# A change to a kernel

A Trainium2 kernel in Tile for eight cores. Each change is traced through the code before it is run; then its result is given, and at the end why.

## The inputs

From the reference program:

~~~python
D_MODEL = 2048
BATCH = 1
SEQ = 256
DEPTH = 2
CTX_LEN = 256
GRID_W = 64
EPS = 1e-6
SHORT_CONV = 3
A_DK = 128
A_DV = 128
A_HEADS = D_MODEL // 128
A_QK = A_HEADS * A_DK
A_WIDTH = A_HEADS * A_DV
DN_CHUNK = 64
B_WIDTH = D_MODEL
C_WIDTH = D_MODEL
C_GROUPS = D_MODEL // 128
C_CHUNK = 128
D_WIDTH = D_MODEL
D_GROUPS = 4
D_GW = D_WIDTH // D_GROUPS
POOL_RADII = (1, 2, 4, 8)
N_EVEN = (DEPTH + 1) // 2
N_ODD = DEPTH // 2
QKV_W = 2 * A_QK + A_WIDTH
EVEN_SPLITS = (QKV_W, QKV_W + A_WIDTH, QKV_W + A_WIDTH + 4 * A_HEADS,
               QKV_W + A_WIDTH + 4 * A_HEADS + B_WIDTH,
               QKV_W + A_WIDTH + 4 * A_HEADS + 2 * B_WIDTH,
               QKV_W + A_WIDTH + 4 * A_HEADS + 3 * B_WIDTH)
EVEN_COLS = QKV_W + A_WIDTH + 4 * A_HEADS + 4 * B_WIDTH
ODD_SPLITS = (2 * C_WIDTH, 3 * C_WIDTH, 3 * C_WIDTH + D_WIDTH)
ODD_COLS = 3 * C_WIDTH + 2 * D_WIDTH
kernel_name = 'hybrid_deltanet_shortconv_chunkmlp_pool_prefix_dit'
~~~

The reference program's inputs, by name, type and shape, before any split over the cores:

~~~text
x: bfloat16 [1, 256, 2048]
c: bfloat16 [1, 2048]
ctx: bfloat16 [1, 256, 2048]
c_ctx: bfloat16 [2048]
ada_w: bfloat16 [2, 2048, 6144]
ada_b: bfloat16 [2, 6144]
norm_w: bfloat16 [2, 2048]
e_w_in: bfloat16 [1, 2048, 16448]
e_conv_qkv: bfloat16 [1, 3, 6144]
e_a_log: bfloat16 [1, 2, 16]
e_dt_bias: bfloat16 [1, 2, 16]
e_head_norm: bfloat16 [1, 128]
e_conv_b: bfloat16 [1, 3, 2048]
e_w_out: bfloat16 [1, 4096, 2048]
o_w_in: bfloat16 [1, 2048, 10240]
o_ln_w: bfloat16 [1, 2048]
o_ln_b: bfloat16 [1, 2048]
o_w_s: bfloat16 [1, 16, 128, 128]
o_b_s: bfloat16 [1, 16, 128]
o_pool_w: bfloat16 [1, 4, 512, 512]
o_pool_scale: bfloat16 [1, 2048]
o_w_out: bfloat16 [1, 4096, 2048]
final_norm_w: bfloat16 [2048]
~~~

## The kernel

This version passes the check below. Parts that the changes do not touch are left out, as marked.

~~~python
import numpy as np
import ml_dtypes
import concourse.bass as bass
from concourse import mybir
BF = mybir.dt.bfloat16
F32 = mybir.dt.float32
ALU = mybir.AluOpType
ACT = mybir.ActivationFunctionType
AX = mybir.AxisListType
EPS = 1e-6
G8 = [list(range(8))]
RADII = (1, 2, 4, 8)
def dbg(*a):
    pass
def input_shard_spec():
    s = ("core_a", "core_b", "hbm")
    return {
        "e_w_out": (None, None, s),
        "o_w_out": (None, None, s),
        "norm_w": (None, s),
        "final_norm_w": (s,),
        "o_pool_scale": (None, s),
# ... lines 23 to 28 left out
def make_consts():
# ... lines 30 to 32 left out
    same = half[:, None] == half[None, :]
# ... lines 34 to 44 left out
    for par in (0, 1):
        fwd = (half == par)[:, None]
        ok = np.where(fwd, i >= j, i <= j)
        m.append(np.where(ok, 0.0, -1e30))
    c["mneg"] = np.concatenate([m[0], m[0], m[1], m[1]], axis=1)
    for b in (1, 2, 4, 8, 16, 32):
        off = (j // (2 * b) == i // (2 * b)) & (j // b != i // b)
        c["lv%d" % b] = -2.0 * off
    c["ones"] = np.ones((128, 128))
    return c
def kernel(tc, ins, outs):
    nc = tc.nc
    V, A, P, T = nc.vector, nc.scalar, nc.gpsimd, nc.tensor
    import contextlib
    es = contextlib.ExitStack()
    with es:
        sb = es.enter_context(tc.tile_pool(name="sb", bufs=1))
        pp = es.enter_context(tc.tile_pool(name="pp", bufs=1, space=bass.MemoryType.PSUM))
        gd = contextlib.ExitStack()
        pre = contextlib.ExitStack()
        cur = [sb]
        def tl(shape, dt, name, tag=None, bufs=1, pool=None):
            return (pool or cur[0]).tile(shape, dt, name=name, tag=tag or name, bufs=bufs)
        SLOT = {"ada0_0": 0, "ada0_1": 1, "w_k": 3, "w_v": 4, "w_q": 5, "ada0_2": 6, "ada1_0": 7, "ada1_1": 0, "ada1_2": 1, "w_cg": 2,
                "w_hb": 3, "w_bg": 4, "w_zb": 5, "w_za": 6, "wo01": 7, "wo00": 0, "w_vo": 1, "w_po0": 2, "w_po1": 3, "w_zd": 4, "w_uo": 5,
                "w_zc": 6, "wo11": 7, "wo10": 0}
        def w8(name, ncol=256):
            return sb.tile([128, 16, ncol], BF, name=name, tag="W8_%d" % SLOT[name])
        def ps(tag="m", bufs=5, dt=F32):
            n = 512 if dt == F32 else 1024
            return pp.tile([128, n], dt, name="ps_" + tag, tag="ps_" + tag, bufs=bufs)
        def w(shape, dt, tag, bufs=2):
            return cur[0].tile(shape, dt, name=tag, tag=tag, bufs=bufs)
        lab = [""]
        pl = {}
        def rec(i_):
            pl.setdefault(lab[0], []).append(i_)
            return i_
        def mm(*a, **k):
            return rec(T.matmul(*a, **k))
        def tr(*a, **k):
            return rec(T.transpose(*a, **k))
        mh = tl([128, 1], F32, "mh")
        V.memset(mh[:], -0.5)
        def rpow(ap):
            return P.tensor_tensor(ap, ap, mh[0:ap.shape[0], :].to_broadcast(list(ap.shape)), ALU.pow)
# ... lines 91 to 95 left out
        def after(a, b, sync=True):
            cls = mybir.DependencyClass.Sync if sync else mybir.DependencyClass.NoSync
            tc.add_manual_dep(a.ins, b.ins.name, mybir.DependencyInfo(cls, mybir.DependencyReason.DATA), reason="load order")
        def bulk(out, in_):
            i_ = dma(out=out, in_=in_)
            if bulkq:
                after(i_, bulkq[-1], False)
            if len(bulkq) >= 3:
                after(i_, bulkq[-3])
            bulkq.append(i_)
            return i_
        own = pid * 256
# ... lines 108 to 114 left out
        off, n = {}, 0
        for k_ in names:
            off[k_] = (n, cm[k_].shape[1])
            n += cm[k_].shape[1]
        nf = off["id64"][0] + 64
        carr = np.concatenate([np.asarray(cm[k_], np.float32) for k_ in names], axis=1).astype(ml_dtypes.bfloat16)
        cd = nc.inline_tensor(carr, name="consts_bf")
        cb = tl([128, n], BF, "cb")
# ... lines 123 to 133 left out
        xo_ = sb.tile([64, 2048], BF, name="xown", tag="W8_2")
# ... lines 135 to 138 left out
        def load_x(i):
            src = ins["x"][0] if i < 2 else ins["ctx"][0]
            return dma(out=xs[i], in_=src[(i % 2) * 128:(i % 2) * 128 + 128, :])
# ... lines 142 to 146 left out
        def C(name):
            o, ww = off[name]
            return cb[:, o:o + ww]
        def CF(name):
            o, ww = off[name]
            return cf[:, o:o + ww]
# ... lines 153 to 177 left out
        W = {}
        def load_w(name, src, coff, ncol=256, pieces=2):
            t_ = w8("w_" + name) if ncol == 256 else tl([128, 16, ncol], BF, "w_" + name)
            for hf in range(pieces):
                kk = 16 // pieces
                bulk(out=t_[:, hf * kk:hf * kk + kk, :], in_=src[:, hf * kk:hf * kk + kk, coff])
            W[name] = t_
        def transpose_rows(src, name, pool=None):
            pt = ps("m", dt=BF)
            tr(pt[:, 0:64], src[:], C("ident")[0:64, 0:64])
            o = tl([128, 64], F32, name, pool=pool)
            V.tensor_copy(o[:], pt[:, 0:64])
            return o
        vc = transpose_rows(vrc, "vc")
        cur[0] = pre.enter_context(tc.tile_pool(name="pre", bufs=1))
# ... lines 193 to 199 left out
        def mod_mm(out, wt, hh, ncol):
            for k in range(16):
                mm(out, lhsT=wt[:, k, hh * 128:hh * 128 + 128], rhs=cT[:, :, 0:ncol, k], start=(k == 0), stop=(k == 15))
        v0 = transpose_rows(vr0, "v0", sb)
        def mod_g(out, wt, hh, ncol):
            for k in range(16):
                mm(out, lhsT=wt[:, k, hh * 128:hh * 128 + 128], rhs=cT[:, :, 0:ncol, k], start=(k == 0), stop=(k == 15))
                if k % 8 == 7:
                    yield
        pay0 = tl([128, 2, 4], F32, "pay0", pool=sb)
        pm = ps("m")
# ... lines 211 to 218 left out
        payi = V.scalar_tensor_tensor(pay0[:, :, 0:2], ms_[:, 2:4, 0:2], 1.0, v0[:, 44:46].unsqueeze(2).to_broadcast([128, 2, 2]), ALU.add, ALU.mult)
        mods = tl([128, 8, 8], F32, "mods", pool=sb)
        with tc.collective(replica_groups=G8, shared_outs=[mods[:]], sems=1) as cc:
            inc = cc.remote_dma_broadcast_einops(mods[:], pay0[:].rearrange("p a b -> p (a b)"), remote_sem=cc.sems[0], repeat="R p f -> S p R f")
            cc.wait_inc(cc.sems[0], inc, acquire=[mods[:]])
        wab = tl([128, 16, 64], BF, "w_ab")
        after(load_x(3), payi)
        after(dma(out=wab[:], in_=win[:, :, 8192:8256]), payi)
        vr1 = tl([64, 128], BF, "vr1")
        V.memset(vr1[:], 0.0)
# ... lines 229 to 236 left out
        for hf in (0, 1):
            after(bulk(out=wk[:, hf * 8:hf * 8 + 8, :], in_=win[:, hf * 8:hf * 8 + 8, bass.ds(own + offs["k"], 256)]), payi)
        W["k"] = wk
        load_w("v", win, bass.ds(own + offs["v"], 256))
# ... lines 241 to 245 left out
        junk2 = tl([128, 2048], BF, "junk2")
        x32 = tl([64, 2048], F32, "x32")
        for i in (4, 0, 1, 2, 3):
            xi, np_ = (xo_[:], 64) if i == 4 else (xs[i], 128)
# ... lines 250 to 255 left out
            if i != 4:
                after(p1_, p2_, False)
            p2_ = rpow(rc_)
            if i == 4:
                A.activation(x32[:], xi, ACT.Copy, scale=rc_)
            else:
                V.tensor_scalar(xi, xi, rc_, None, ALU.mult)
        onesf = tl([128, 128], F32, "onesf", pool=sb)
        V.memset(onesf[:], 1.0)
        md = mods[:].rearrange("p r (h c) -> p (r h) c", h=2)
        def h_cols(ks):
            for k in ks:
                pt = ps("m", dt=BF) if k % 3 else ps("acc", 2, BF)
                for i in range(4):
                    tr(pt[:, i * 128:i * 128 + 128], xs[i][:, k * 128:k * 128 + 128], C("ident"))
                for s_ in (0, 1):
                    o_ = hT[k][:, s_ * 256:s_ * 256 + 256]
                    if s_ == 0 or k % 4 == 3:
                        V.tensor_scalar(o_, pt[:, s_ * 256:s_ * 256 + 256], md[:, k, s_:s_ + 1], md[:, k, 2 + s_:3 + s_], ALU.mult, ALU.add)
                    else:
                        A.activation(o_, pt[:, s_ * 256:s_ * 256 + 256], ACT.Identity, scale=md[:, k, s_:s_ + 1], bias=md[:, k, 2 + s_:3 + s_])
        pwm = ps("o", 1)
        def warm(label, n_):
            l_, lab[0] = lab[0], label
            for _ in range(n_):
                mm(pwm[:, 0:nf], lhsT=C("ident"), rhs=cb[:, 0:nf], start=True, stop=True)
            lab[0] = l_
        warm("w0", 20)
        warm("w1", 8)
        warm("w2", 5)
        h32 = tl([128, 16, 64], F32, "h32")
        lab[0] = "x32"
        for q in (0, 1):
            pt = ps("m")
            for kk in range(8):
                tr(pt[:, kk * 64:kk * 64 + 64], x32[:, (q * 8 + kk) * 128:(q * 8 + kk) * 128 + 128], CF("ident")[0:64, 0:64])
            hv = h32[:, q * 8:q * 8 + 8, :].rearrange("p k (s t) -> p k s t", s=2)
            V.tensor_tensor(hv, pt[:].rearrange("p (k s t) -> p k s t", k=8, s=2), md[:, q * 8:q * 8 + 8, 0:2].unsqueeze(3).to_broadcast([128, 8, 2, 32]), ALU.mult)
# ... lines 294 to 297 left out
        for k in range(16):
            if k % 8 == 0:
                lab[0] = "hT%d" % (k // 8)
                h_cols(range(k // 8 * 3, k // 8 * 3 + 3))
                if k == 0:
                    lab[0] = "v1"
                    v1 = transpose_rows(vr1, "v1", sb)
                lab[0] = "pab%d" % (k // 8)
            mm(pab[0:64, 0:64], lhsT=wab32[:, k, :], rhs=h32[:, k, :], start=(k == 0), stop=(k == 15))
        pay_ab = tl([128, 64], F32, "pay_ab", pool=sb)
        V.memset(pay_ab[:], 0.0)
        abi = V.tensor_scalar(pay_ab[0:64, :], pab[0:64, 0:64], v1[0:64, 27:28], None, ALU.add)
        def gather(src, shape, dt, name, tag=None, bufs=1, pool=None):
            g = (pool or sb).tile([128, 8] + shape, dt, name=name, tag=tag or name, bufs=bufs)
            nd = "abc"[:len(shape)]
            pat = "R p %s -> S p R %s" % (" ".join(nd), " ".join(nd))
            with tc.collective(replica_groups=G8, shared_outs=[g[:]], sems=1) as cc:
                inc_ = cc.remote_dma_broadcast_einops(g[:], src, remote_sem=cc.sems[0], repeat=pat)
                cc.wait_inc(cc.sems[0], inc_, acquire=[g[:]])
            return g
# ... lines 318 to 323 left out
        AB = gather(pay_ab[:], [64], F32, "AB")
        lab[0] = "hT2"
        h_cols(range(6, 16))
        lab[0] = "pc"
        pc = ps("m")
        pcv = pc[:, 0:8].rearrange("p (n c) -> p n c", n=2)
        alog = tl([64, 64], F32, "alog", pool=sb)
        V.tensor_copy(alog[:], v1[0:64, 28:29].to_broadcast([64, 64]))
        for par in (0, 1):
            for d in (0, 1):
                hf = par if d == 0 else 1 - par
                mm(pcv[hf * 64:hf * 64 + 64, par, :], lhsT=alog[:], rhs=selt[:, d * 4:d * 4 + 4], start=True, stop=True)
        coef = tl([128, 2, 4], F32, "coef", pool=sb)
        A.activation(coef[:].rearrange("p a b -> p (a b)"), pc[:, 0:8], ACT.Exp)
        ncoef = tl([128, 2, 4], F32, "ncoef", pool=sb)
        V.tensor_scalar(ncoef[:], coef[:], -1.0, None, ALU.mult)
# ... lines 340 to 342 left out
        cur[0] = gd.enter_context(tc.tile_pool(name="gd", bufs=1, reuse_waits="tile"))
        vrec, arec = [], []
        def inproj(wt, cols, ntok, tag="acc", bufs=2):
            p_ = ps(tag, bufs)
            m_ = cols.stop - cols.start
            for k in range(16):
                mm(p_[0:m_, 0:ntok], lhsT=wt[:, k, cols], rhs=hT[k][:, 0:ntok], start=(k == 0), stop=(k == 15))
                if k % 4 == 3:
                    yield
            return p_
        def run(g):
            try:
                while True:
                    next(g)
            except StopIteration as e_:
                return e_.value
        def conv3(src, ntok, taps, tag, eng=V):
            acc = w([128, ntok], F32, tag)
            A.activation(acc[:], src[:, 0:ntok], ACT.Copy, scale=taps[1])
            segs = [(0, 4, 64)] + ([(256, 1, 256)] if ntok == 512 else [])
            for o_, r_, l_ in segs:
                sv = src[:, o_:o_ + r_ * l_].rearrange("p (r l) -> p r l", r=r_)
                av = acc[:, o_:o_ + r_ * l_].rearrange("p (r l) -> p r l", r=r_)
                vrec.append(eng.scalar_tensor_tensor(av[:, :, 1:], sv[:, :, :-1], taps[0], av[:, :, 1:], ALU.mult, ALU.add))
                eng.scalar_tensor_tensor(av[:, :, :-1], sv[:, :, 1:], taps[2], av[:, :, :-1], ALU.mult, ALU.add)
            return acc
        def conv3p(src, ntok, taps, tag):
            acc = tl([128, ntok], F32, tag, "vts")
            arec.append(A.activation(acc[:], src[:, 0:ntok], ACT.Copy, scale=taps[1]))
            sh_ = [tl([128, ntok], F32, "csh%d" % q, ("AT", "kts")[q]) for q in (0, 1)]
            for q in (0, 1):
                A.activation(sh_[q][:], src[:, 0:ntok], ACT.Copy, scale=taps[2 * q])
            for o_, r_, l_ in [(0, 4, 64)] + ([(256, 1, 256)] if ntok == 512 else []):
                av, s0, s1 = [t_[:, o_:o_ + r_ * l_].rearrange("p (r l) -> p r l", r=r_) for t_ in (acc, sh_[0], sh_[1])]
                P.tensor_tensor(av[:, :, 1:], s0[:, :, :-1], av[:, :, 1:], ALU.add)
                P.tensor_tensor(av[:, :, :-1], s1[:, :, 1:], av[:, :, :-1], ALU.add)
            return acc
        def silu2(out, src, ntok, tag):
            t_ = w([128, ntok], F32, tag, 1)
            A.activation(t_[:], src, ACT.Tanh, scale=0.5)
            vrec.append(V.scalar_tensor_tensor(out, t_[:], 1.0, src, ALU.add, ALU.mult))
        def project(nm, idx, h, ntok):
            p_ = yield from inproj(W[nm], slice(h * 128, h * 128 + 128), ntok)
            taps = [v1[:, jt * 6 + idx * 2 + h:jt * 6 + idx * 2 + h + 1] for jt in range(3)]
            acc = conv3p(p_, ntok, taps, "caccp") if nm == "v" else conv3(p_, ntok, taps, "cacc%d" % ntok)
            s2 = tl([128, ntok], BF, "s2%s%d" % (nm, h))
            silu2(s2[:], acc[:], ntok, "cth%d" % ntok)
            return s2
        def inv_norm(srcs, ntok, scale, name):
            nt = ntok // 128
            pq = ps("m")
            rn = tl([128, 2, nt], F32, name)
            for h in (0, 1):
                sq = w([128, ntok], BF, "sq%d" % ntok, 1)
                A.activation(sq[:], srcs[h][:], ACT.Square)
                for t in range(nt):
                    mm(pq[:, h * nt + t:h * nt + t + 1], lhsT=sq[:, t * 128:t * 128 + 128], rhs=C("ones")[:, 0:1], start=True, stop=True)
                V.tensor_scalar(rn[:, h, :], pq[:, h * nt:h * nt + nt], scale, 4 * EPS * scale, ALU.mult, ALU.add)
                rpow(rn[:, h, :])
            rn = rn[:].rearrange("p h t -> p t h")
            return rn
        BASE = (256, 0)
        def chunk(n, d):
            s, m = n // 4, n % 4
            c_ = m if d == 0 else 3 - m
            return BASE[s] + 64 * c_, c_, c_ % 2
        HS = (slice(0, 64), slice(64, 128))
        MSEL = (slice(0, 4, 3), slice(1, 3))
        ab = tl([64, 2, 8, 32], F32, "ab", "dg", 2)
        for s in (0, 1):
            P.tensor_copy(ab[:, s], AB[0:64, :, s * 32:s * 32 + 32])
        ab = ab[:].rearrange("p s r t -> p (s r t)")
        first = len(bulkq)
        load_w("q", win, bass.ds(own + offs["q"], 256))
        after(bulkq[first], abi)
        after(dma(out=cb[:, nf:], in_=cd[:, nf:]), abi)
        def load_wo(src, name):
            v_ = src.rearrange("(k p) c -> p k c", p=128)
            t_ = [None, None]
            for hf in (1, 0):
                t_[hf] = w8("%s%d" % (name, hf))
                for q in (0, 1):
                    bulk(out=t_[hf][:, q * 8:q * 8 + 8, :], in_=v_[:, hf * 16 + q * 8:hf * 16 + q * 8 + 8, :])
            return t_
        ada02 = w8("ada0_2")
        bulk(out=ada02[:], in_=ada_v[0][:, :, bass.ds(own + 4096, 256)])
        ada1 = []
        for t in range(3):
            ada1.append(w8("ada1_%d" % t))
            bulk(out=ada1[t][:], in_=ada_v[1][:, :, bass.ds(own + 2048 * t, 256)])
        for nm in ("cg", "hb", "bg", "zb", "za"):
            load_w(nm, win, bass.ds(own + offs[nm], 256))
        wo0 = load_wo(ins["e_w_out"][0], "wo0")
        xo = tl([128, 2, 256], BF, "xo", pool=sb)
# ... lines 437 to 440 left out
        load_w("vo", owin, bass.ds(own + 2048, 256))
        pg0 = pid - pid % 2
        load_w("po0", owin, bass.ds(pg0 * 256 + 6144, 256))
        load_w("po1", owin, bass.ds(pg0 * 256 + 6400, 256))
        load_w("zd", owin, bass.ds(own + 8192, 256))
        load_w("uo", owin, bass.ds(own, 256))
# ... lines 447 to 457 left out
        dma(out=fnw[:], in_=ins["final_norm_w"].rearrange("(a c) -> a c", a=1).to_broadcast([128, 256]))
        lab[0] = "py"
        py = ps("m")
        pyv = py[:, 0:32].rearrange("p (n c) -> p n c", n=8)
        for n_ in range(8):
            for d in (0, 1):
                t0, _, hf = chunk(n_, d)
                lastsel = mm(pyv[hf * 64:hf * 64 + 64, n_, :], lhsT=ab[:, t0:t0 + 64], rhs=selt[:, d * 4:d * 4 + 4], start=True, stop=True)
        yv = tl([128, 32], F32, "yv")
        V.tensor_copy(yv[:], py[:, 0:32])
        ny = tl([128, 32], F32, "ny")
        V.scalar_tensor_tensor(ny[:], yv[:], -1.0, yv[:], ALU.mult, ALU.min)
# ... lines 470 to 485 left out
        gbc = tl([128, 2, 4, 2], F32, "gbc")
        lv = ll[:].rearrange("p (u v c) -> p v u c", v=2, c=4)
        V.tensor_tensor(gbc[:], lv[:, :, :, 0:2], ncoef[:, :, 0:2].unsqueeze(2).to_broadcast([128, 2, 4, 2]), ALU.mult)
        gb = tl([128, 8, 4], F32, "gb")
        V.scalar_tensor_tensor(gb[:].rearrange("p (u v) c -> p u v c", v=2), ll[:].rearrange("p (u v c) -> p u v c", v=2, c=4), -1.0,
                               coef[:].unsqueeze(1).to_broadcast([128, 4, 2, 4]), ALU.mult, ALU.mult)
        dbg("gb", gb[:])
        dbg("yv", yv[:])
        lab[0] = "pgt"
        pgt = ps("m")
        for par in (0, 1):
            mm(pgt[0:8, par * 128:par * 128 + 128], lhsT=gbc[:, par].rearrange("p a b -> p (a b)"), rhs=CF("ident"), start=True, stop=True)
        pgs = pgt[0:8, 0:256].rearrange("p (a b) -> p a b", a=4)
        X = tl([8, 4, 64], F32, "scanx")
        V.tensor_copy(X[:, 0::3, :], pgs[:, 0::3, :])
# ... lines 501 to 513 left out
        V.tensor_tensor(Xo[:, 1], tot.to_broadcast([8, 4, 64]), Xo[:, 0], ALU.subtract)
        lab[0] = "pg0"
        pg = ps("m")
        pgv = pg[:, 0:64].rearrange("p (q n h) -> p q n h", q=4, n=8)
# ... lines 518 to 523 left out
        def cols8(ap):
            return ap.rearrange("p n h -> p (n h)").unsqueeze(2).to_broadcast([128, 8, 64])
        def diag(ap, dt, name, tag, eng=V):
            o = tl([128, 8, 64], dt, name, tag, 2)
            eng.tensor_tensor(o[:], CF("id64").unsqueeze(1).to_broadcast([128, 8, 64]), cols8(ap), ALU.mult)
            return o
        def v8(ap):
            return ap[:].rearrange("p (a b) -> p a b", a=8)
        Es, dfi = [], []
        for st_ in (0, 1):
# ... lines 534 to 537 left out
            pe = ps("m")
            mm(pe[:].rearrange("p (a b) -> p a b", a=2), lhsT=C("ident"), rhs=C("mneg").unsqueeze(1).to_broadcast([128, 2, 256]), start=True, stop=False)
            mm(pe[:], lhsT=CF("bones"), rhs=dg[:].rearrange("p a b -> p (a b)"), start=False, stop=True)
            df = w([128, 8, 64], F32, "df", 1)
            dfi.append(V.tensor_tensor(df[:], v8(pe), cols8(gcs), ALU.subtract))
            e_ = tl([128, 8, 64], BF, "E%d" % st_)
            exi = A.activation(e_[:], df[:], ACT.Exp)
            Es.append(e_)
        lab[0] = "k"
        del vrec[:]
        kT = [run(project("k", 1, h, 512)) for h in (0, 1)]
        lab[0] = "rk"
        after(vrec[0], xoi, False)
        after(dfi[0], vrec[-1], False)
        rkn = inv_norm(kT, 512, 1.0, "rkn")
        rkp = tl([128, 8, 2], F32, "rkp")
        for hf in (0, 1):
# ... lines 555 to 562 left out
        GB = []
        for st_ in (0, 1):
# ... lines 565 to 568 left out
            for m in range(4):
                for h in (0, 1):
                    for d in (0, 1):
                        t0, _, hf = chunk(n0 + m, d)
                        mm(pGv[HS[hf], m, h, :], lhsT=kT[h][:, t0:t0 + 64], rhs=kT[h][:, t0:t0 + 64], start=True, stop=True)
            N = tl([128, 8, 64], BF, "N%d" % st_)
            V.tensor_tensor(N[:], v8(pG), cols8(rkp[:, n0:n0 + 4, :]), ALU.mult)
            GB.append(N)
        for st_ in (0, 1):
            N = GB[st_]
            dgb = diag(sc_[:, 3, st_ * 4:st_ * 4 + 4, :], BF, "dgb%d" % st_, "dgb", P if st_ else V)
            lab[0] = "pB%d" % st_
            pB = ps("m")
            mm(pB[:], lhsT=C("bones"), rhs=dgb[:].rearrange("p a b -> p (a b)"), start=True, stop=True)
            V.tensor_tensor(N[:], v8(pB), N[:], ALU.mult)
        Ns = []
        for st_ in (0, 1):
            V.tensor_tensor(GB[st_][:], GB[st_][:], Es[st_][:], ALU.mult)
            Ns.append(GB[st_])
        P.tensor_tensor(Es[1][:], Es[1][:], cols8(rkp[:, 4:8, :]), ALU.mult)
        lab[0] = "init"
        NL = [{}, {}]
        RT = [None, None]
        idb = C("id64").unsqueeze(1).to_broadcast([128, 8, 64])
        LV = (1, 2, 4, 8, 16, 32)
        for b in LV:
            for s in (0, 1):
                NL[s][b] = tl([128, 8, 64], BF, "NL%d_%d" % (b, s))
                (V if b <= 2 else P).tensor_tensor(NL[s][b][:], Ns[s][:], C("lv%d" % b).unsqueeze(1).to_broadcast([128, 8, 64]), ALU.mult)
        for s in (0, 1):
            rt = w([128, 8, 2, 64], BF, "RT%d" % s)
            V.tensor_tensor(rt[:, :, 0, :], NL[s][1][:], idb, ALU.add)
            pU = ps("m")
            for pr in range(8):
                for hs in HS:
                    mm(pU[hs, pr * 64:pr * 64 + 64], lhsT=NL[s][1][hs, pr, :], rhs=C("id64")[hs, :], start=True, stop=True)
            V.tensor_tensor(rt[:, :, 1, :], v8(pU), idb, ALU.add)
            RT[s] = rt
        lab[0] = "v"
        vT = [run(project("v", 2, h, 512)) for h in (0, 1)]
        lab[0] = ""
        k_, v_ = pl["k"], pl["v"]
        after(arec[0], exi, False)
        def tok_major(src, dst):
            pt = ps("m", dt=BF)
            for t in range(4):
                for h in (0, 1):
                    tr(pt[:, t * 256 + h * 128:t * 256 + h * 128 + 128], src[h][:, t * 128:t * 128 + 128], C("ident"))
            A.copy(dst[:].rearrange("p a b -> p (a b)"), pt[:])
        kts = tl([128, 8, 128], BF, "kts")
        vts = tl([128, 8, 128], BF, "vts")
        AT = tl([128, 4, 2, 2, 64], BF, "AT")
        P.memset(AT[:], 0.0)
        rqp = tl([128, 4, 2], F32, "rqp")
        mcol = tl([128, 8], F32, "mcol", pool=sb)
        qT, qg = [], []
        egl = tl([128, 8, 2, 2], F32, "egl")
        def fillers():
            tok_major(kT, kts)
            yield
            for h in (0, 1):
                qT.append((yield from project("q", 0, h, 256)))
            rqn = inv_norm(qT, 256, 128.0, "rqn")
            for hf in (0, 1):
                for q in (0, 1):
                    tlx = q if hf == 0 else 1 - q
                    V.tensor_copy(rqp[HS[hf], MSEL[q], :], rqn[HS[hf], tlx, :].unsqueeze(1).to_broadcast([64, 2, 2]))
            yield
            pg = ps("m")
            pgv = pg[:, 0:64].rearrange("p (q n h) -> p q n h", q=4, n=8)
            for par in (0, 1):
                for qi in (0, 1):
                    if qi:
                        mm(pgv[:, qi, par::2, :], lhsT=Xo[:, qi, 2 * par:2 * par + 2, :].rearrange("p a b -> p (a b)"), rhs=CF("ident")[0:8, 0:8], start=True, stop=True)
                    mm(pgv[:, 2 + qi, par::2, :], lhsT=X[:, 2 * par + qi, 63:64].to_broadcast([8, 128]), rhs=CF("ident")[0:8, 0:8], start=True, stop=True)
            V.tensor_copy(gg[:, 1:4].rearrange("p q n h -> p (q n h)"), pg[:, 16:64])
            dbg("gg", gg[:])
            sb0 = tl([128, 8, 2], F32, "sb0")
            V.tensor_tensor(sb0[:], gg[:, 0], gb[:, :, 2:4], ALU.add)
            A.activation(sc_[:, 0], sb0[:], ACT.Exp)
            A.activation(sc_[:, 1], gg[:, 1], ACT.Exp)
            V.tensor_tensor(sc_[:, 0:2], sc_[:, 0:2], rkp[:].unsqueeze(1).to_broadcast([128, 2, 8, 2]), ALU.mult)
            egc = tl([128, 4, 2], F32, "egc")
            A.activation(egc[:], gg[:, 0, 4:8], ACT.Exp)
            egh = tl([128, 2, 8, 2], F32, "egh")
            A.activation(egh[:], gg[:, 2:4], ACT.Exp)
            for d in (0, 1):
                V.tensor_copy(egl[:, 0::2, d, :], egh[:, d, 0::2, :])
                V.tensor_copy(egl[:, 1::2, d, :], egh[:, 1 - d, 1::2, :])
            yield
            pQ = ps("m")
            pQv = pQ[:].rearrange("p (m h i) -> p m h i", m=4, h=2)
            for m in range(4):
                for h in (0, 1):
                    for d in (0, 1):
                        t0, _, hf = chunk(4 + m, d)
                        mm(pQv[HS[hf], m, h, :], lhsT=kT[h][:, t0:t0 + 64], rhs=qT[h][:, t0:t0 + 64], start=True, stop=True)
            dgq = diag(rqp[:], BF, "dgq", "dgb")
            V.tensor_tensor(Es[1][:], v8(pQ), Es[1][:], ALU.mult)
            yield
            pB = ps("m")
            mm(pB[:], lhsT=C("bones"), rhs=dgq[:].rearrange("p a b -> p (a b)"), start=True, stop=True)
            Ev = Es[1][:].rearrange("p (m h) i -> p m h i", m=4)
            pBv = pB[:].rearrange("p (m h i) -> p m h i", m=4, h=2)
            for hf in (0, 1):
                for q in (0, 1):
                    V.tensor_tensor(AT[HS[hf], MSEL[q], :, (hf + q) % 2, :], pBv[HS[hf], MSEL[q], :, :], Ev[HS[hf], MSEL[q], :, :], ALU.mult)
            V.tensor_tensor(egc[:], egc[:], rqp[:], ALU.mult)
            dge = diag(egc[:], BF, "dge", "dgb")
            for hf, cn in ((0, "hlo"), (1, "hhi")):
                yield
                pr_ = ps("m")
                mm(pr_[:], lhsT=C(cn), rhs=dge[:].rearrange("p a b -> p (a b)"), start=True, stop=True)
                o = tl([128, 4, 2, 64], BF, "qg%d" % hf)
                pv = pr_[:].rearrange("p (m h i) -> p m h i", m=4, h=2)
                for q in (0, 1):
                    c_ = (0, 2)[q] if hf == 0 else (3, 1)[q]
                    for h in (0, 1):
                        V.tensor_tensor(o[:, MSEL[q], h, :], pv[:, MSEL[q], h, :], qT[h][:, c_ * 64:c_ * 64 + 64].unsqueeze(1).to_broadcast([128, 2, 64]), ALU.mult)
                qg.append(o)
            yield
            tok_major(vT, vts)
            yield
            pm = ps("acc", 2)
            MW = [ada02] + ada1
            for t in range(4):
                for hh in (0, 1):
                    yield from mod_g(pm[:, (t * 2 + hh) * 2:(t * 2 + hh) * 2 + 2], MW[t], hh, 1)
            yield
            mc = tl([128, 8, 2], F32, "mc", pool=sb)
            V.tensor_copy(mc[:].rearrange("p a b -> p (a b)"), pm[:, 0:16])
            V.tensor_tensor(mcol[:], mc[:, :, 0], mc[:, :, 1], ALU.add)
            V.tensor_tensor(mcol[:], mcol[:], v0[:, 36:44], ALU.add)
            V.scalar_tensor_tensor(mcol[:, 4:6], mcol[:, 4:6], 1.0, v0[:, 46:48], ALU.add, ALU.mult)
        fl = fillers()
        def fill(n_=1):
            for _ in range(n_):
                next(fl, None)
        Ru, Rw = [None, None], [None, None]
        Us = {}
        def stage_u(s, b):
            rt = RT[s]
            pU = ps("m")
            ii = []
            for pr in range(8):
                for hs in HS:
                    ii.append(mm(pU[hs, pr * 64:pr * 64 + 64], lhsT=NL[s][b][hs, pr, :], rhs=rt[hs, pr, 1, :], start=True, stop=True))
            U = w([128, 8, 64], BF, "U%d" % s, 1)
            A.copy(U[:].rearrange("p a b -> p (a b)"), pU[:])
            Us[s] = U
        def stage_r(s, b):
            n0 = s * 4
            rt, U = RT[s], Us[s]
            ii = []
            if b == 32:
                pR = ps("m")
                ii.append(mm(v8(pR), lhsT=C("ident"), rhs=rt[:, :, 0, :], start=True, stop=True))
                for pr in range(8):
                    for hs in HS:
                        ii.append(mm(pR[hs, pr * 64:pr * 64 + 64], lhsT=U[hs, pr, :], rhs=rt[hs, pr, 0, :], start=False, stop=True, skip_group_check=True))
                    Ru[s] = tl([128, 8, 64], BF, "Ru%d" % s)
                Rw[s] = tl([128, 8, 64], BF, "Rw%d" % s)
                V.tensor_tensor(Ru[s][:], v8(pR), cols8(sc_[:, 2, n0:n0 + 4, :]), ALU.mult)
                V.tensor_tensor(Rw[s][:], v8(pR), cols8(sc_[:, 0, n0:n0 + 4, :]), ALU.mult)
                return
            rn = w([128, 8, 2, 64], BF, "RT%d" % s)
            for q in (1, 0):
                pR = ps("m")
                if q:
                    ii.append(mm(pR[:], lhsT=C("ident"), rhs=rt[:, q * 4:q * 4 + 4].rearrange("p a b c -> p (a b c)"), start=True, stop=True))
                kw = dict(start=False, stop=True, skip_group_check=True) if q else dict(start=True, stop=True)
                for pi in range(4):
                    pr = q * 4 + pi
                    for hs in HS:
                        ii.append(mm(pR[hs, pi * 128:pi * 128 + 64], lhsT=U[hs, pr, :], rhs=rt[hs, pr, 0, :], **kw))
                        ii.append(mm(pR[hs, pi * 128 + 64:pi * 128 + 128], lhsT=rt[hs, pr, 0, :], rhs=U[hs, pr, :], **kw))
                dst = rn[:, q * 4:q * 4 + 4].rearrange("p a b c -> p (a b c)")
                if q:
                    A.copy(dst, pR[:])
                else:
                    V.tensor_tensor(dst, pR[:], rt[:, 0:4].rearrange("p a b c -> p (a b c)"), ALU.add)
            RT[s] = rn
        lab[0] = "lv"
        prev = None
        for b in LV[1:]:
            stage_u(0, b)
            fill()
            if prev:
                stage_r(1, prev)
                fill()
            stage_r(0, b)
            fill()
            stage_u(1, b)
            fill()
            prev = b
        stage_r(1, 32)
        fill(1000)
        lab[0] = ""
        gt0, sh1, a1, gt1 = [[mcol[:, t * 2 + hh:t * 2 + hh + 1] for hh in (0, 1)] for t in range(4)]
        seq = []
        for g_ in ("w0", "x32", "w1", "hT0", "v1", "pab0", "hT1", "pab1", "hT2", "w2", "pc", "py", k_[:12], "pgt", k_[12:], "pg0", "pe0", "pe1", v_[:16],
                   "rk", "pG0", "pG1", v_[16:24], "pB0", "pB1", v_[24:], "init", "lv"):
            seq += pl[g_] if isinstance(g_, str) else g_
        for a_, b_ in zip(seq, seq[1:]):
            after(b_, a_, False)
        wTn = []
        for hf in (0, 1):
            pw = ps("m")
            for m in range(4):
                d = 0 if m % 2 == hf else 1
                t0, c_, _ = chunk(4 + m, d)
                for h in (0, 1):
                    mm(pw[:, (m * 2 + h) * 64:(m * 2 + h) * 64 + 64], lhsT=kts[HS[hf], (c_ // 2) * 2 + h, :], rhs=Rw[1][HS[hf], m * 2 + h, :], start=True, stop=True)
            o = tl([128, 4, 2, 64], BF, "wTn%d" % hf)
            A.mul(o[:].rearrange("p b c e -> p (b c e)"), pw[:], -1.0)
            wTn.append(o)
        zer = tl([128, 1], BF, "zer")
        V.memset(zer[:], 0.0)
        po = ps("o", 1)
        mm(po[:], lhsT=C("ident"), rhs=zer[:].to_broadcast([128, 512]), start=True, stop=True)
        pov = po[:].rearrange("p (h c i) -> p h c i", h=2, c=4)
        kw = dict(start=False, stop=True, skip_group_check=True)
        def x_step(m):
            n_ = 4 + m
            Sx = S[n_ - 1]
            p1 = ps("m")
            for d in (0, 1):
                t0, c_, hf = chunk(n_, d)
                ti = c_ // 2
                for h in (0, 1):
                    mm(p1[HS[hf], h * 128:h * 128 + 128], lhsT=Ru[1][HS[hf], m * 2 + h, :], rhs=vts[HS[hf], ti * 2 + h, :], start=True, stop=False)
                    mm(p1[HS[hf], h * 128:h * 128 + 128], lhsT=wTn[hf][:, m, h, :], rhs=Sx[d][:, h, :], start=False, stop=True)
            vn = w([128, 2, 128], BF, "vn", 2)
            V.tensor_copy(vn[:].rearrange("p h c -> p (h c)"), p1[:, 0:256])
            for h in (0, 1):
                for d in (0, 1):
                    t0, c_, hf = chunk(n_, d)
                    mm(pov[:, h, c_, :], lhsT=Sx[d][:, h, :], rhs=qg[hf][:, m, h, :], **kw)
                mm(pov[:, h, (MSEL[0] if m in (0, 3) else MSEL[1]), :], lhsT=vn[:, h, :], rhs=AT[:, m, h], **kw)
        PT, Qm = [], []
        for n_ in range(7):
# ... lines 810 to 812 left out
            for d in (0, 1):
                t0, c_, hf = chunk(n_, d)
                ti = (1 - s) * 2 + c_ // 2
                for h in (0, 1):
                    mm(puv[HS[hf], h, 0, :], lhsT=Ru[s][HS[hf], m * 2 + h, :], rhs=vts[HS[hf], ti * 2 + h, :], start=True, stop=True)
                    if n_:
                        mm(puv[HS[hf], h, 1, :], lhsT=Rw[s][HS[hf], m * 2 + h, :], rhs=kts[HS[hf], ti * 2 + h, :], start=True, stop=True)
            na = 2 if n_ else 1
            uw = w([128, 2, 2, 128], BF, "uw", 3)
            for h in (0, 1):
                A.mul(uw[:, h, 0:na, :], puv[:, h, 0:na, :], sc_[:, 1, n_, h:h + 1])
            qn, pn = [None, None], [None, None]
            for d in (0, 1):
                t0, c_, hf = chunk(n_, d)
                ti = (1 - s) * 2 + c_ // 2
                pq = ps("m")
                pqv = pq[:].rearrange("p (h a c) -> p h a c", h=2, a=2)
                for h in (0, 1):
                    mm(pqv[:, h, 0, :], lhsT=kts[HS[hf], ti * 2 + h, :], rhs=uw[HS[hf], h, 0, :], start=True, stop=True)
                    if n_:
                        mm(pqv[:, h, 1, :], lhsT=uw[HS[hf], h, 1, :], rhs=kts[HS[hf], ti * 2 + h, :], start=True, stop=True)
                qn[d] = tl([128, 2, 128], BF, "Q%d_%d" % (n_, d), "Q%d" % d, 5)
                (A.copy if d else V.tensor_copy)(qn[d][:], pqv[:, :, 0, :])
                if n_:
                    pn[d] = tl([128, 2, 128], BF, "P%d_%d" % (n_, d), "P%d" % d, 4)
                    P.tensor_tensor(pn[d][:], C("ident").unsqueeze(1).to_broadcast([128, 2, 128]), egl[:, n_, d, :].unsqueeze(2).to_broadcast([128, 2, 128]), ALU.mult)
                    V.tensor_tensor(pn[d][:], pn[d][:], pqv[:, :, 1, :], ALU.subtract)
            PT.append(pn)
            Qm.append(qn)
        S = [list(Qm[0])]
        for n_ in range(1, 7):
            sn = []
            for d in (0, 1):
                p_ = ps("m")
                for h in (0, 1):
                    mm(p_[:, h * 128:h * 128 + 128], lhsT=PT[n_][d][:, h, :], rhs=S[-1][d][:, h, :], start=True, stop=True)
                o = tl([128, 2, 128], BF, "S%d_%d" % (n_, d), "S%d" % d, 5)
                V.tensor_tensor(o[:].rearrange("p h c -> p (h c)"), p_[:, 0:256], Qm[n_][d][:].rearrange("p h c -> p (h c)"), ALU.add)
                sn.append(o)
            S.append(sn)
            if n_ >= 3:
                x_step(n_ - 3)
        yb = tl([128, 2, 256], BF, "yb")
        za2 = []
        for h in (0, 1):
            cols = slice(h * 128, h * 128 + 128)
            pc_ = run(inproj(W["cg"], cols, 256))
            cs = w([128, 256], F32, "cs", 1)
            A.copy(cs[:], pc_[:, 0:256])
            ph = run(inproj(W["hb"], cols, 256))
            ch = w([128, 256], F32, "ch", 1)
            V.tensor_tensor(ch[:], ph[:, 0:256], cs[:], ALU.mult)
            taps = [v1[:, 18 + 2 * jt + h:19 + 2 * jt + h] for jt in range(3)]
            acc = conv3(ch, 256, taps, "cacc256")
            pb = run(inproj(W["bg"], cols, 256))
            V.tensor_tensor(acc[:], acc[:], pb[:, 0:256], ALU.mult)
            pz = run(inproj(W["zb"], cols, 256))
            z2 = w([128, 256], F32, "z2")
            silu2(z2[:], pz[:, 0:256], 256, "cth256")
            V.scalar_tensor_tensor(yb[:, h, :], acc[:], 0.5, z2[:], ALU.mult, ALU.mult)
        for h in (0, 1):
            pz = run(inproj(W["za"], slice(h * 128, h * 128 + 128), 256))
            z2 = tl([128, 256], F32, "za2%d" % h)
            silu2(z2[:], pz[:, 0:256], 256, "cth256")
            V.tensor_scalar(z2[:], z2[:], 0.5, v1[:, 24:25], ALU.mult, ALU.mult)
            za2.append(z2)
        dbg("yb", yb[:])
        YB = gather(yb[:].rearrange("p a b -> p (a b)"), [512], BF, "YB", "G8", 2)
        sqo = w([128, 512], BF, "sq512", 1)
        A.activation(sqo[:], po[:], ACT.Square)
        pq = ps("m")
        for q in range(4):
            mm(pq[:, q:q + 1], lhsT=sqo[:, q * 128:q * 128 + 128], rhs=C("ones")[:, 0:1], start=True, stop=True)
        ro = tl([128, 4], F32, "ro")
        V.tensor_scalar(ro[:], pq[:, 0:4], 1.0 / 128, EPS, ALU.mult, ALU.add)
# ... lines 888 to 899 left out
        YO = gather(yo[:], [512], BF, "YO", "G8", 2)
        gd.close()
        cur[0] = es.enter_context(tc.tile_pool(name="l1", bufs=1, reuse_waits="tile"))
# ... lines 903 to 912 left out
        HB = []
        def split(dst, src):
            V.tensor_copy(dst[:, :, 0], src)
            V.tensor_tensor(dst[:, :, 1], src, dst[:, :, 0], ALU.subtract)
        for e in (0, 1):
            pay1 = tl([128, 258 + 4 * e], BF, "pay1%d" % e)
            V.tensor_copy(pay1[:, 256:257], sh1[e])
            V.memset(pay1[:, 257:258], 0.0)
            p_ = ps("acc", 2)
            order = [(YB, 16 + k, k) for k in range(16)] + [(YO, k, k) for k in range(16)]
            for i, (Y, wk_, k) in enumerate(order):
                mm(p_[:, 0:256], lhsT=wo0[wk_ // 16][:, wk_ % 16, e * 128:e * 128 + 128], rhs=Y[:, k // 2, (k % 2) * 256:(k % 2) * 256 + 256], start=(i == 0), stop=(i == 31))
            V.scalar_tensor_tensor(x2[:, e, :], p_[:, 0:256], gt0[e], xT[:, e, :], ALU.mult, ALU.add)
            V.tensor_scalar(pay1[:, 0:256], x2[:, e, :], a1[e], None, ALU.mult)
            A.activation(sq2[:, e, :], x2[:, e, :], ACT.Square)
            if e:
# ... lines 929 to 931 left out
                split(pay1[:, 258:262].rearrange("p (t q) -> p t q", t=2), pss[:, 0:2])
            HB.append(gather(pay1[:], [258 + 4 * e], BF, "HB%d" % e, "GH%d" % e, 1, cur[0]))
        dbg("x2", x2[:])
        r1 = tl([128, 2], F32, "r1")
# ... lines 936 to 945 left out
        KO = list(range(0, 16, 2)) + list(range(1, 16, 2))
        def hb(k, sl):
            return HB[k % 2][:, k // 2, sl]
        def tform(wt, h, name):
            p_ = ps("acc", 2)
            for i, k in enumerate(KO):
                mm(p_[:, 0:257], lhsT=wt[:, k, h * 128:h * 128 + 128], rhs=hb(k, slice(0, 257)), start=(i == 0), stop=(i == 15))
            o = w([128, 257], F32, name)
            V.tensor_tensor(o[:, 0:256], p_[:, 0:256], rrep[:], ALU.mult)
            V.tensor_copy(o[:, 256:257], p_[:, 256:257])
            return o
        vg = tl([128, 2, 256], BF, "vg")
# ... lines 958 to 969 left out
        ST = gather(st[:], [4], F32, "ST")
        pt_ = tl([128, 2, 512], BF, "pt_")
        for t in (0, 1):
            pp_ = ps("acc", 2)
            for q in (0, 1):
                for i, k in enumerate(KO):
                    mm(pp_[:, q * 256:q * 256 + 256], lhsT=hb(k, slice(t * 128, t * 128 + 128)), rhs=W["po%d" % q][:, k, :], start=(i == 0), stop=(i == 15))
            if t:
                A.activation(pt_[:, t, :], pp_[:], ACT.Copy, scale=r1[:, t:t + 1])
            else:
                V.tensor_scalar(pt_[:, t, :], pp_[:], r1[:, t:t + 1], None, ALU.mult)
        def silu2b(o):
            hb_ = w([128, 1], F32, "hb_")
            V.tensor_scalar(hb_[:], o[:, 256:257], 0.5, None, ALU.mult)
            t_ = w([128, 256], F32, "cth256", 1)
            A.activation(t_[:], o[:, 0:256], ACT.Tanh, scale=0.5, bias=hb_[:])
            V.tensor_scalar(o[:, 0:256], o[:, 0:256], o[:, 256:257], None, ALU.add)
            V.scalar_tensor_tensor(o[:, 0:256], t_[:], 1.0, o[:, 0:256], ALU.add, ALU.mult)
            return o[:, 0:256]
# ... lines 989 to 995 left out
        for h in (0, 1):
# ... lines 997 to 1001 left out
            ys = w([128, 256], F32, "ys")
            V.tensor_scalar(ys[:], pd[:, 0:256], v1[:, 25 + h:26 + h], 0.5, ALU.mult, ALU.mult)
            V.tensor_tensor(yd[:, h * 256:h * 256 + 256], ys[:], z2, ALU.mult)
        dbg("yd", yd[:])
        YD = gather(yd[:], [512], BF, "YD", "G8", 2)
# ... lines 1007 to 1021 left out
        for g in (0, 1):
            mm(pe2[:, g * 128:g * 128 + 128], lhsT=lnb[:, g * 128:g * 128 + 128], rhs=rs[:, g, :], start=True, stop=False)
            mm(pe2[:, g * 128:g * 128 + 128], lhsT=C("ones")[0:1, :], rhs=bs[:, g * 128:g * 128 + 128], start=False, stop=True)
        V.tensor_copy(ex[:].rearrange("p a b -> p (a b)"), pe2[:, 0:256])
        vl = tl([128, 2, 256], BF, "vl")
# ... lines 1027 to 1038 left out
        for h in (0, 1):
# ... lines 1040 to 1047 left out
            sm = w([128, 256], F32, "sm")
            V.scalar_tensor_tensor(sm[:].rearrange("p (t q) -> p t q", t=2), psx[:, 0:256].rearrange("p (t q) -> p t q", t=2), v1[:, 29 + h:30 + h],
                                   ex[:, h, :].unsqueeze(1).to_broadcast([128, 2, 128]), ALU.mult, ALU.add)
            V.tensor_tensor(yc[:, h * 256:h * 256 + 256], sm[:], ug[:], ALU.mult)
        dbg("yc", yc[:])
        YC = gather(yc[:], [512], BF, "YC", "G8", 2)
# ... lines 1054 to 1068 left out
        for t in (0, 1):
            p_ = ps("acc", 2)
            order = [(YD, 16 + k, k) for k in range(16)] + [(YC, k, k) for k in range(16)]
            for i, (Y, wk_, k) in enumerate(order):
                mm(p_[:, 0:256], lhsT=Y[:, k // 2, (k % 2) * 256 + t * 128:(k % 2) * 256 + t * 128 + 128], rhs=wo1[wk_ // 16][:, wk_ % 16, :], start=(i == 0), stop=(i == 31))
            x3 = w([128, 256], F32, "x3")
            V.tensor_tensor(x3[:], p_[:, 0:256], gtr[:], ALU.mult)
            V.tensor_tensor(x3[:], x3[:], x2t[:, t, :], ALU.add)
            jk = w([128, 256], F32, "vjk")
# ... lines 1078 to 1082 left out
        FB = gather(pay2[:], [520], BF, "FB", "GH", 1, cur[0])
# ... lines 1084 to 1092 left out
~~~

## The check

Each version is built for the chip and then run in the instruction-level simulator with its race detector on. The run must end, and the outputs must be finite and agree with the reference within bounds. A version can fail by a data race, a semaphore race, a deadlock, NaN or inf, wrong values, a read of memory that it has not written, or a refusal by the build. The simulator fills memory that was never written with NaN and refuses most reads of bytes that still belong to an earlier tile. Tile gives a tile its slot at its first write; tiles of one tag take their slots in the order in which the code first writes them, while other ready work may be reordered; a deadlock over slots is found when the kernel is built.

## Change 1, to the kernel above

~~~diff
--- before.py
+++ after.py
@@ -381,13 +381,15 @@
             t_ = w([128, ntok], F32, tag, 1)
             A.activation(t_[:], src, ACT.Tanh, scale=0.5)
             vrec.append(V.scalar_tensor_tensor(out, t_[:], 1.0, src, ALU.add, ALU.mult))
-        def project(nm, idx, h, ntok):
-            p_ = yield from inproj(W[nm], slice(h * 128, h * 128 + 128), ntok)
+        def finish(nm, idx, h, ntok, p_):
             taps = [v1[:, jt * 6 + idx * 2 + h:jt * 6 + idx * 2 + h + 1] for jt in range(3)]
             acc = conv3p(p_, ntok, taps, "caccp") if nm == "v" else conv3(p_, ntok, taps, "cacc%d" % ntok)
             s2 = tl([128, ntok], BF, "s2%s%d" % (nm, h))
             silu2(s2[:], acc[:], ntok, "cth%d" % ntok)
             return s2
+        def project(nm, idx, h, ntok):
+            p_ = yield from inproj(W[nm], slice(h * 128, h * 128 + 128), ntok)
+            return finish(nm, idx, h, ntok, p_)
         def inv_norm(srcs, ntok, scale, name):
             nt = ntok // 128
             pq = ps("m")
@@ -605,27 +607,29 @@
             V.tensor_tensor(rt[:, :, 1, :], v8(pU), idb, ALU.add)
             RT[s] = rt
         lab[0] = "v"
-        vT = [run(project("v", 2, h, 512)) for h in (0, 1)]
+        vp = [run(inproj(W["v"], slice(h * 128, h * 128 + 128), 512)) for h in (0, 1)]
+        vT = []
         lab[0] = ""
         k_, v_ = pl["k"], pl["v"]
-        after(arec[0], exi, False)
         def tok_major(src, dst):
             pt = ps("m", dt=BF)
             for t in range(4):
                 for h in (0, 1):
                     tr(pt[:, t * 256 + h * 128:t * 256 + h * 128 + 128], src[h][:, t * 128:t * 128 + 128], C("ident"))
             A.copy(dst[:].rearrange("p a b -> p (a b)"), pt[:])
-        kts = tl([128, 8, 128], BF, "kts")
-        vts = tl([128, 8, 128], BF, "vts")
-        AT = tl([128, 4, 2, 2, 64], BF, "AT")
-        P.memset(AT[:], 0.0)
         rqp = tl([128, 4, 2], F32, "rqp")
         mcol = tl([128, 8], F32, "mcol", pool=sb)
-        qT, qg = [], []
+        qT, qg, tm = [], [], []
         egl = tl([128, 8, 2, 2], F32, "egl")
         def fillers():
-            tok_major(kT, kts)
-            yield
+            for h in (0, 1):
+                vT.append(finish("v", 2, h, 512, vp[h]))
+                yield
+            kts = tl([128, 8, 128], BF, "kts")
+            vts = tl([128, 8, 128], BF, "vts")
+            AT = tl([128, 4, 2, 2, 64], BF, "AT")
+            P.memset(AT[:], 0.0)
+            tm.extend((kts, vts, AT))
             for h in (0, 1):
                 qT.append((yield from project("q", 0, h, 256)))
             rqn = inv_norm(qT, 256, 128.0, "rqn")
@@ -687,8 +691,9 @@
                         V.tensor_tensor(o[:, MSEL[q], h, :], pv[:, MSEL[q], h, :], qT[h][:, c_ * 64:c_ * 64 + 64].unsqueeze(1).to_broadcast([128, 2, 64]), ALU.mult)
                 qg.append(o)
             yield
+            tok_major(kT, kts)
             tok_major(vT, vts)
-            yield
+            yield "mods"
             pm = ps("acc", 2)
             MW = [ada02] + ada1
             for t in range(4):
@@ -703,7 +708,8 @@
         fl = fillers()
         def fill(n_=1):
             for _ in range(n_):
-                next(fl, None)
+                if next(fl, "mods") == "mods":
+                    break
         Ru, Rw = [None, None], [None, None]
         Us = {}
         def stage_u(s, b):
@@ -763,11 +769,12 @@
             prev = b
         stage_r(1, 32)
         fill(1000)
+        kts, vts, AT = tm
         lab[0] = ""
         gt0, sh1, a1, gt1 = [[mcol[:, t * 2 + hh:t * 2 + hh + 1] for hh in (0, 1)] for t in range(4)]
         seq = []
-        for g_ in ("w0", "x32", "w1", "hT0", "v1", "pab0", "hT1", "pab1", "hT2", "w2", "pc", "py", k_[:12], "pgt", k_[12:], "pg0", "pe0", "pe1", v_[:16],
-                   "rk", "pG0", "pG1", v_[16:24], "pB0", "pB1", v_[24:], "init", "lv"):
+        for g_ in ("w0", "x32", "w1", "hT0", "v1", "pab0", "hT1", "pab1", "hT2", "w2", "pc", "py", k_[:9], "pgt", k_[9:], "pg0", "pe0", "pe1", v_[:4], "rk", "pG0", "pG1", v_[4:16],
+                   "pB0", "pB1", v_[16:24], "init", v_[24:], "lv"):
             seq += pl[g_] if isinstance(g_, str) else g_
         for a_, b_ in zip(seq, seq[1:]):
             after(b_, a_, False)
@@ -852,6 +859,8 @@
             S.append(sn)
             if n_ >= 3:
                 x_step(n_ - 3)
+        for _ in fl:
+            pass
         yb = tl([128, 2, 256], BF, "yb")
         za2 = []
         for h in (0, 1):
~~~

### Trace

1. The diff, hunk by hunk.
 - Hunk 1 splits `project` into `finish` (taps, convolution, `silu2`) and a thin generator around `inproj`.
 - Hunk 2 has `vp` hold two raw PSUM tiles of tag `ps_acc`. `vT` starts empty, the NoSync edge `after(arec[0], exi, False)` goes, `kts`/`vts`/`AT` and the `P.memset` move into `fillers`, and the list `tm` is new.
 - Hunk 3 moves `tok_major(kT, kts)` beside `tok_major(vT, vts)` and turns a bare yield into `yield "mods"`.
 - Hunk 4 makes `fill` stop at "mods".
 - Hunk 5 unpacks `tm` and reorders the PE chain `seq`.
 - Hunk 6 drains `fl` after the state loop.

2. Names. `finish` takes `p_`, reads `v1`, and calls `conv3p` for "v". `project` stays a generator, because `yield from` is in it, and returns `s2`; `run(project("k", ...))` and `yield from project("q", ...)` therefore still get a tile. In `fillers`, `kts`, `vts` and `AT` are locals, assigned before every use there. The outer names come from `kts, vts, AT = tm` after `fill(1000)`, and their readers (`wTn`, `x_step`, the `puv` loop) are all below that line. `vT` is a kernel-level list, appended twice before `tok_major(vT, vts)`. Names are in order.

3. How many fills occur before "mods"? In the loop over b = 2, 4, 8, 16, 32, the first trip has `prev` None and makes 3 fills; the other four make 4 each, so 19 in all. Yields in `fillers`: 1 and 2 after the two `finish` calls; 3 to 10 from the two q projections (four yields per 16 k); 11 after `rqp`; 12 after `egl`; 13 after the `Es[1]` product; 14 and 15 at the top of the two `hf` trips; 16 after that loop; 17 is "mods". So "mods" is reached at fill 17, in trip b = 32 after `stage_r(1, 16)`.

4. Consequence: fills 18 and 19 resume past "mods", since `fill` only breaks the one call. They create `pm = ps("acc", 2)` and run `mod_g` for k 0..7 and 8..15. Then `fill(1000)` sees None values until the generator ends, when the default "mods" breaks the loop. The whole modulation therefore still runs here, and `for _ in fl` finds nothing. Is `tm` filled by then? Yes, on the third `next`. Is `mcol` written? Yes, at the generator's end, before the slices `gt0`, `sh1`, `a1`, `gt1` are read in the layer tail. The intended postponement does not occur, but every value is produced as before.

5. Late fillers against their readers. `stage_r(0, 32)` reads `sc_[:, 0, ...]` for `Rw`. That slice is written between yields 11 and 12, thus by fill 12, in trip b = 16 (fills 12 to 15). `stage_r(0, 32)` lies between fills 17 and 18 and `stage_r(1, 32)` after 19, so both are traced after the write. `qg` and `egl` are complete by fill 16. `kts` is written at fill 17; its first reader is the `pw` loop below. Read-before-write closes.

6. Tag `ps_acc`, two slots. Order of first writes: k0, k1, v0, v1, q0, q1, `pm`. v0 needs k0's release, whose readers are the `conv3` instructions of k; v1 needs k1's. Now v0 and v1 both stay live until `finish`. q0 comes at fill 3, after `finish` for h = 0 at fill 1 and for h = 1 at fill 2. Those use only ScalarE, GpSimd and VectorE, with no matmul, so q0's wait does not depend on a later PE instruction. `pm` waits for the readers of q0, likewise non-PE. No cycle here.

7. Tags `vts`, `AT`, `kts`, one slot each. `conv3p` takes `caccp` on `vts`, `csh0` on `AT`, `csh1` on `kts`. Trip h = 0 writes them, h = 1 takes them after the h = 0 readers, then come the real tiles. `AT` is first written by `P.memset` in the third filler step, after both `finish` calls. `kts` and `vts` are first written by `A.copy` in `tok_major`, also after. Moving the `tl` calls below `finish` is required for this, and it was done: had they stayed above, the handle order would have been out of step with the writes. Sizes match: [128, 512] F32 is 2048 bytes, as are [128, 8, 128] and [128, 4, 2, 2, 64] in BF. GpSimd in `conv3p` touches only SBUF copies, so the PSUM tile is read by ScalarE `activation` and by nothing on GpSimd, which the Trainium skill (PSUM page) says cannot access PSUM.

8. PE chain. `pl["k"]` has 32 entries: `k_[:9]` and `k_[9:]` cover them. `pl["v"]` has 32, all from `inproj`: `[:4]`, `[4:16]`, `[16:24]`, `[24:]` cover them once, in order. Could the new place of "rk" close a loop? "rk" needs `kT`, thus the last k matmul and non-PE work; `v_[:4]` before it needs only k0's release. "pG" needs `kT`, "pB" diagonals, "init" the `NL` tiles; none reads v. `v_[24:]` after "init" is needed only by `finish`, in "lv". All edges agree with data order. `ps_m` tiles in trace order (rk, pG0, pG1, pB0, pB1, init, lv) match `seq` order.

9. Label check: the filler matmuls made in the loop and in `fill(1000)` are under "lv", since `lab[0] = ""` comes after. `pl["lv"]` is in trace order, including `pm`'s matmuls, so the chain stays consistent with the slot order of `ps_m` and `ps_acc`. The two `tok_major` calls in a row take two of five `ps_m` slots, each released by its own `A.copy`.

10. The removed edge from `exi` to `arec[0]` was NoSync. `exi` writes `E*` from `df`; `arec[0]` reads v's PSUM and writes `caccp`. They share no bytes, so nothing is left unordered. `arec` is still appended to and no longer read. The left `after(dfi[0], vrec[-1], False)` is executed before v's `silu2` appends, so `vrec[-1]` is still k's.

11. Weight slots. The `ada1` reads release W8_7, W8_0 and W8_1 for later loads. Nothing before them on PE needs those later weights; `w_q`, the only weight used in "lv" besides them, is loaded first. No tag is new, so no space grows. `input_shard_spec` and `make_consts` are partly left out and play no part.

12. Weighing. The oddity found, "mods" passed inside the loop, costs only the intended overlap. The riskiest new access is q0's write into the `ps_acc` slot of `vp[0]`, closed by both `finish` calls preceding `project("q", ...)`. The forecast is that the version passes.

Verdict before the run: it passes the check (chance of passing: 88 in 100).

### Result

The version passed the check.

## Why change 1 passed

A near version deadlocked:

~~~text
concourse.bass_interp.DeadlockException: Deadlock detected!
Tile csh0_905 (needed by I-907, InstActivation from kernel.py::374) is waiting for a slot of tag 'AT' of pool 'gd' (bufs=1); all of that tag's slots are held by AT_879.
Tile caccp_955 (needed by I-956, InstActivation from kernel.py::371) is waiting for a slot of tag 'vts' of pool 'gd' (bufs=1); all of that tag's slots are held by caccp_903.
Tile ps_acc_988 (needed by I-989, InstMatmult from kernel.py::84) is waiting for a slot of tag 'ps_acc' (without tag= or offset=, a tile's tag is its name) of pool 'pp' (bufs=2); all of that tag's slots are held by ps_acc_843, ps_acc_860.
[cut]
~~~

From that version to this one:

~~~diff
--- before.py
+++ after.py
@@ -618,11 +618,7 @@
                     tr(pt[:, t * 256 + h * 128:t * 256 + h * 128 + 128], src[h][:, t * 128:t * 128 + 128], C("ident"))
             A.copy(dst[:].rearrange("p a b -> p (a b)"), pt[:])
-        kts = tl([128, 8, 128], BF, "kts")
-        vts = tl([128, 8, 128], BF, "vts")
-        AT = tl([128, 4, 2, 2, 64], BF, "AT")
-        P.memset(AT[:], 0.0)
         rqp = tl([128, 4, 2], F32, "rqp")
         mcol = tl([128, 8], F32, "mcol", pool=sb)
-        qT, qg = [], []
+        qT, qg, tm = [], [], []
         egl = tl([128, 8, 2, 2], F32, "egl")
         def fillers():
@@ -630,4 +626,9 @@
                 vT.append(finish("v", 2, h, 512, vp[h]))
                 yield
+            kts = tl([128, 8, 128], BF, "kts")
+            vts = tl([128, 8, 128], BF, "vts")
+            AT = tl([128, 4, 2, 2, 64], BF, "AT")
+            P.memset(AT[:], 0.0)
+            tm.extend((kts, vts, AT))
             for h in (0, 1):
                 qT.append((yield from project("q", 0, h, 256)))
@@ -769,4 +770,5 @@
         stage_r(1, 32)
         fill(1000)
+        kts, vts, AT = tm
         lab[0] = ""
         gt0, sh1, a1, gt1 = [[mcol[:, t * 2 + hh:t * 2 + hh + 1] for hh in (0, 1)] for t in range(4)]
~~~

In this version the place most easily broken is tag `AT`, which has one slot and two kinds of user. `conv3p` borrows it for `csh0`, and the real `AT` is first written by `P.memset(AT[:], 0.0)`. The rule, as stated for Tile, is that a tile takes its slot at its first write and tiles of one tag are first written in code order.

Here the memset stands in `fillers` below both `finish` calls, so both `csh0` tiles come and go before `AT` takes the slot.

The near version kept the memset above `fillers` while `finish` had already moved inside. The message shows the result: `csh0_905` waits for tag 'AT', held by `AT_879`. `AT` is released only after its last readers in `x_step`, and filling it needs the q projection. The q projection likely is `ps_acc_988`, waiting for `ps_acc_843` and `ps_acc_860`, likely `vp[0]` and `vp[1]`. Those are freed only by the `conv3p` activations, one of which writes `csh0_905`: a ring. `caccp_955` waits behind `caccp_903`, whose adds read that `csh0`.

In the original kernel the same memset was safe because both `run(project("v", ...))` calls were written before it. The near version's deadlock is found at build, so it yields no program.

On a chip. No chip run of this version is shown, and a pass in the simulator leaves that open.

The trace in hindsight. The forecast was right. Step 7 decided it: the memset comes "in the third filler step, after both `finish` calls". Step 6 supports it with q0 first written at fill 3, after the `finish` calls of fills 1 and 2; these counts hold, as do the 19 fills and "mods" at fill 17.

False: step 7, "Moving the `tl` calls below `finish` is required for this": only the memset had to move. A handle takes no slot; only the memset's write did, and the message shows tag 'vts' held by `caccp_903`, not by `vts`. False: step 11, "w_q, the only weight used in "lv" besides them". `MW = [ada02] + ada1` also uses `ada02`, in W8_6.

The pass settles the reordered `seq` of step 8 and the postponement that never happens in step 4, for the checker.

To carry over. When work that borrows single-slot tags is moved later in the code, check that each borrower's first write still precedes the first write, a memset included, of the long-lived tile sharing its tag.
